# A change to a kernel

A Trainium2 kernel in raw Bass. Each change is traced through the code before it is run; then its result is given, and at the end why.

## The inputs

From the reference program:

~~~python
D_MODEL = 1024
BATCH = 1
SEQ = 256
DEPTH = 2
HEAD_DIM = 64
A_HEADS = 8
A_KV_RANK = 128
IDX_HEADS = 4
IDX_DIM = 64
IDX_TOPK_MAX = 256
B_HEADS = 8
C_HEADS = 16
MOBA_BLOCK = 256
MOBA_TOPK = 3
Q_BLOCK = 128
D_FF = -(-8 * D_MODEL // (3 * 256)) * 256
DEEPNORM_ALPHA = (2 * DEPTH) ** 0.25
DEEPNORM_BETA = (8 * DEPTH) ** -0.25
EVEN_IN = A_HEADS * HEAD_DIM + A_KV_RANK + IDX_HEADS * IDX_DIM + IDX_DIM + IDX_HEADS + 3 * B_HEADS * HEAD_DIM
ODD_IN = 3 * C_HEADS * HEAD_DIM
NEG = -1e30
kernel_name = "hybrid_dsa_stickbreak_moba_deepnorm"
_drawn_inputs = setup_inputs
def setup_inputs(seed: int = 0) -> dict:
    key = jax.random.key(seed)
    ks = jax.random.split(key, 16)
    n_even = (DEPTH + 1) // 2
    n_odd = DEPTH // 2
    f32 = jnp.float32
    nrm = lambda k, shp, s: jax.random.normal(k, shp, f32) * s
    return {
        "x": jax.random.normal(ks[0], (BATCH, SEQ, D_MODEL), f32),
        "even_w_in": nrm(ks[1], (n_even, D_MODEL, EVEN_IN), D_MODEL ** -0.5),
        "even_kv_norm": 1.0 + nrm(ks[2], (n_even, A_KV_RANK), 0.05),
        "even_w_uk": nrm(ks[3], (n_even, A_HEADS, HEAD_DIM, A_KV_RANK), A_KV_RANK ** -0.5),
        "even_w_uv": nrm(ks[4], (n_even, A_HEADS, A_KV_RANK, HEAD_DIM), A_KV_RANK ** -0.5),
        "even_w_out": nrm(ks[5], (n_even, D_MODEL, D_MODEL), D_MODEL ** -0.5 * DEEPNORM_BETA),
        "odd_w_in": nrm(ks[6], (n_odd, D_MODEL, ODD_IN), D_MODEL ** -0.5),
        "odd_w_out": nrm(ks[7], (n_odd, D_MODEL, D_MODEL), D_MODEL ** -0.5 * DEEPNORM_BETA),
        "ln_mix_g": 1.0 + nrm(ks[8], (DEPTH, D_MODEL), 0.05),
        "ln_mix_b": nrm(ks[9], (DEPTH, D_MODEL), 0.02),
        "ffn_gate": nrm(ks[10], (DEPTH, D_MODEL, D_FF), D_MODEL ** -0.5),
        "ffn_up": nrm(ks[11], (DEPTH, D_MODEL, D_FF), D_MODEL ** -0.5),
        "ffn_down": nrm(ks[12], (DEPTH, D_FF, D_MODEL), D_FF ** -0.5 * DEEPNORM_BETA),
        "ln_ffn_g": 1.0 + nrm(ks[13], (DEPTH, D_MODEL), 0.05),
        "ln_ffn_b": nrm(ks[14], (DEPTH, D_MODEL), 0.02),
    }
def setup_inputs(seed=0):
    import zlib
    import numpy as np
    out = dict(_drawn_inputs(seed))
    spreads = {}
    factors = {'even_kv_norm': 8.0}
    for name, (base, spread) in spreads.items():
        noise = np.random.default_rng([zlib.crc32(name.encode()), seed]).standard_normal(out[name].shape)
        drawn = base * np.exp(spread * noise) if base else spread * noise
        out[name] = __import__('jax').numpy.asarray(drawn.astype(out[name].dtype))
    for name, factor in factors.items():
        out[name] = (out[name] * factor).astype(out[name].dtype)
    return out
~~~

## The kernel

This version passes the check below. Parts that the changes do not touch are left out, as marked.

~~~python
from contextlib import ExitStack
import concourse.bass as bass
from concourse import mybir
F32 = mybir.dt.float32
F32R = mybir.dt.float32r
ALU = mybir.AluOpType
ACT = mybir.ActivationFunctionType
AX_X = mybir.AxisListType.X
P = 128
D = 1024
S = 256
KT = D // P
# ... lines 13 to 19 left out
ALPHA = (2 * 2) ** 0.25
LN_EPS, RMS_EPS = 1e-5, 1e-6
CW = 2048
HW = CW // 2
RING, RAW = 6, 2
# ... lines 25 to 38 left out
TRI = 3 * P
def build(nc, x, xT, stream, w_uk, w_uv, kv_norm, ln_rows, consts, out):
    with ExitStack() as ctx:
        def sb(name, shape, dt=F32):
            return ctx.enter_context(nc.sbuf_tensor(name, shape, dt))
        def sem(name):
            return ctx.enter_context(nc.semaphore(name))
# ... lines 46 to 58 left out
        grow = qT[:, 0:4, :].rearrange("p k s -> p (k s)")
        brow = qT[:, 4:8, :].rearrange("p k s -> p (k s)")
        prob = sb("prob", [P, 4, TRI])
# ... lines 62 to 70 left out
        bank = [ctx.enter_context(nc.psum_tensor(f"bank{b}", [P, 512], F32)) for b in range(8)]
# ... lines 72 to 81 left out
        first = kT[:].rearrange("p k s -> p (k s)")
        FIRST = [slice(i * CW // 2, (i + 1) * CW // 2) for i in range(2)]
        QUARTER = [slice(i * CW // 4, (i + 1) * CW // 4) for i in range(4)]
# ... lines 85 to 94 left out
        stats = small[:, 104:140].rearrange("p (t c) -> p t c", t=2)
        mv = small[:, 152:156].rearrange("p (t c) -> p t c", t=2)
# ... lines 97 to 100 left out
        raw_loaded = [[sem(f"raw_loaded{i}{j}") for j in range(2)] for i in range(RAW)]
        xT_loaded = [sem(f"xT_loaded{i}") for i in range(2)]
        first_loaded = [sem(f"first_loaded{i}") for i in range(2)]
        first_hi, first_lo = sem("first_hi"), sem("first_lo")
        dist_loaded = sem("dist_loaded")
        x_loaded, par_loaded, rows_loaded = sem("x_loaded"), sem("par_loaded"), sem("rows_loaded")
        whi_ready, wlo_ready, chunk_used = sem("whi_ready"), sem("wlo_ready"), sem("chunk_used")
        hThi_ready, hTlo_ready = sem("hThi_ready"), sem("hTlo_ready")
        proj_evac = sem("proj_evac")
        eps_set, zeros_set = sem("eps_set"), sem("zeros_set")
        widx_done, widx_ready = sem("widx_done"), sem("widx_ready")
        hThi0_ready, hTlo0_ready, hT0_ready = sem("hThi0_ready"), sem("hTlo0_ready"), sem("hT0_ready")
        craw_done, ff_turned = sem("craw_done"), sem("ff_turned")
        msq_ready, clnv_ready, crstd_ready, c_ready, ctr_done, cT_ready = (
            sem("msq_ready"), sem("clnv_ready"), sem("crstd_ready"), sem("c_ready"), sem("ctr_done"), sem("cT_ready"))
        dots_done, relu_done, idx_step, idx_masked, topk_step, dsel_ready = (
            sem("dots_done"), sem("relu_done"), sem("idx_step"), sem("idx_masked"), sem("topk_step"),
            sem("dsel_ready"))
        ukT_done, ukT_ready, kA_done, vA_done, kA_ready, vA_ready = (
            sem("ukT_done"), sem("ukT_ready"), sem("kA_done"), sem("vA_done"), sem("kA_ready"), sem("vA_ready"))
        scores_done, logits_done, max_done, probs_ready = (
            sem("scores_done"), sem("logits_done"), sem("max_done"), sem("probs_ready"))
        probT_done, probT_ready, pv_done = sem("probT_done"), sem("probT_ready"), sem("pv_done")
        rinv_ready, pnorm_ready, oThi_ready, oTlo_ready = (
            sem("rinv_ready"), sem("pnorm_ready"), sem("oThi_ready"), sem("oTlo_ready"))
        z_done, absz_ready, e_ready, l_ready, sp_ready, sp_masked, rem_done, a_exp, a_masked = (
            sem("z_done"), sem("absz_ready"), sem("e_ready"), sem("l_ready"), sem("sp_ready"), sem("sp_masked"),
            sem("rem_done"), sem("a_exp"), sem("a_masked"))
        acc_done, res_done, stat_done, mv_ready, lnv_ready, rstd_ready, norm_ready = (
            sem("acc_done"), sem("res_done"), sem("stat_done"), sem("mv_ready"), sem("lnv_ready"),
            sem("rstd_ready"), sem("norm_ready"))
        tr0_done, tr1_done, scaled = sem("tr0_done"), sem("tr1_done"), sem("scaled")
        gate_done, silu_ready, amul_ready, ahi_ready, alo_ready = (
            sem("gate_done"), sem("silu_ready"), sem("amul_ready"), sem("ahi_ready"), sem("alo_ready"))
# ... lines 135 to 140 stand in the diff
        SLOTS0 = 18
        FILL0 = [(4 + s // 2, s % 2) for s in range(12)] + [(10, 0), (11, 0), (10, 1), (11, 1), (12, 0), (12, 1)]
        Z_AT, R_AT, BV_AT = {0: 0, 5: 1, 8: 2, 11: 3}, {3: 0, 7: 1, 10: 2, 13: 3}, {5: 0, 10: 1, 12: 2, 15: 3}
        S_AT, T_AT, AV_AT = {5: 0, 8: 1, 11: 2, 13: 3}, {8: 0, 11: 1, 13: 2, 15: 3}, {10: 0, 12: 1, 15: 2, 16: 3}
        EARLY = (0, 5, 11)
        BOTH_AT = (10, 12)
        SLOTS1 = 22
        FILL1 = [(4 + s // 2, s % 2) for s in range(SLOTS1)]
        C_START = (0, 5, 10, 15)
        CS_AT = {u: r for r, u in enumerate(C_START)}
        CL_AT = {u + e: 2 * r + e for r, u in enumerate(C_START) for e in range(2)}
        CT_AT = {u + 4: r for r, u in enumerate(C_START)}
        CV_AT = {u + 5: r for r, u in enumerate(C_START)}
        USES = [(q, half) for q in range(2, 12) for half in range(2) if L1_WHAT[q][0] != "v" or half == 0]
        QK_TILES = [(q, half) for q, half in USES if L1_WHAT[q][0] != "v"]
        A_PAIRS, B_PAIRS, C_PAIRS = A_HEADS // 2, B_HEADS // 2, C_HEADS // 2
        PV = {}
        for s in range(SLOTS0):
            for kind, at in (("B", BV_AT), ("A", AV_AT)):
                if s in at:
                    PV[kind, at[s]] = len(PV)
        for j in range(C_PAIRS):
            PV["C", j] = len(PV)
        SOFT_PV = [PV["A", j] for j in range(A_PAIRS)] + [PV["C", j] for j in range(C_PAIRS)]
        LOOPS = (PAIRS - 3) // 2
        WARM = 11
        FF_SLOT = [t % 4 for t in range(FT - 2)] + [4, 5]
        TR_BANK = (4, 0, 4)
        def o_place(kind, j):
            if kind == "C":
# ... lines 171 to 178 left out
        def both_kts(s):
            return slice(AV_AT[s], 5 + BV_AT[s], 4 + BV_AT[s] - AV_AT[s])
# ... lines 181 to 196 left out
        def _(sp):
            half = (slice(0, HW), slice(HW, CW))
            sp.dma_start(first[:, FIRST[0]], stream[0][:, FIRST[0]]).then_inc(first_loaded[0], 16)
            for j in range(2):
                sp.dma_start(hT[:, 4 * j:4 * j + 4], xT[:, 4 * j:4 * j + 4]).then_inc(xT_loaded[j], 16)
            sp.dma_start(first[:, FIRST[1]], stream[0][:, FIRST[1]]).then_inc(first_loaded[1], 16)
# ... lines 203 to 208 left out
            def pairs_of_chunks(first, end):
                with sp.Fori(first // RAW, end // RAW) as i:
# ... lines 211 to 216 left out
            for c in range(L1_IN - 1, L1_OUT + 1):
                for j in range(2):
                    sp.wait_ge(wlo_ready, 2 * (c - RAW) + j - 1)
                    at = L1_IN + L1_ORDER[c - L1_IN] if L1_IN <= c < L1_OUT else c
                    sp.dma_start(raw[:, c % RAW, half[j]], stream[at][:, half[j]]).then_inc(raw_loaded[c % RAW][j], 16)
            pairs_of_chunks(L1_OUT + 1, CHUNKS)
            for t in range(2):
                for a in range(2):
                    cols = slice(a * 512, (a + 1) * 512)
                    sp.wait_ge(norm_ready, 12 + 2 * t + a + 1)
                    sp.dma_start(out[t][:, cols], h[:, t, cols]).then_inc(stored, 16)
            sp.wait_ge(stored, 64)
        @block.gpsimd
        def _(pool):
# ... lines 231 to 257 left out
            for n in range(4):
# ... lines 259 to 264 left out
                pool.dma_start(grow, ln_rows[n, 0].partition_broadcast(P)).then_inc(rows_loaded, 16)
                pool.dma_start(brow, ln_rows[n, 1].partition_broadcast(P)).then_inc(rows_loaded, 16)
                if n < 3:
                    for b in range(4):
                        part = (slice(None), slice(2 * b, 2 * b + 2), slice(0, P))
                        pool.wait_ge(hT0_ready, 4 * n + b + 1)
                        nc.gpsimd.tensor_tensor(hTlo[part], hT[part], hThi[part].bitcast(F32), ALU.subtract
                                                ).then_inc(hTlo0_ready, 1)
        @block.scalar
        def _(act):
# ... lines 275 to 313 left out
            def norm_rstd(n, t):
                k = 2 * n + t
                act.wait_ge(mv_ready, k + 1)
                nc.scalar.activation(lnv[:, t:t + 1], mv[:, t, 1:2], ACT.Ln, bias=eps[:, 0:1]).then_inc(lnv_ready, 1)
                act.wait_ge(lnv_ready, k + 1)
                nc.scalar.activation(rstd[:, t:t + 1], lnv[:, t:t + 1], ACT.Exp, scale=-0.5).then_inc(rstd_ready, 1)
            def norm(n):
# ... lines 321 to 323 left out
                for b in range(4):
                    part = (slice(None), slice(2 * b, 2 * b + 2), slice(0, P))
# ... lines 326 to 335 left out
            def first_quarter(i):
                act.wait_ge(first_loaded[i // 2], 16)
                nc.scalar.copy(whi[:, 0, QUARTER[i]], first[:, QUARTER[i]]).then_inc(first_hi, 1)
# ... lines 339 to 394 left out
            def fill_split_hi(c, half):
                if half == 0:
                    act.wait_ge(chunk_used, c - RING + 1)
                split_hi_half(c, half)
# ... lines 399 to 404 left out
                    if n >= 2:
                        act.wait_ge(sp_ready, n - 1)
                    nc.scalar.activation(e, bank[n % 2][:, 0:TRI], ACT.Abs).then_inc(absz_ready, 1)
                    act.wait_ge(absz_ready, n + 1)
                    nc.scalar.activation(e, e, ACT.Exp, scale=-1.0).then_inc(e_ready, 1)
                    act.wait_ge(e_ready, n + 1)
                    nc.scalar.activation(e, e, ACT.Ln, bias=1.0).then_inc(l_ready, 1)
            def stick_hi(m):
                act.wait_ge(sp_masked, 2 * m + 2)
                if m:
                    act.wait_ge(rem_done, 2 * m)
                nc.scalar.copy(sp_near(oThi), scratch[:, 2:4, 0:S]).then_inc(sphi_ready, 1)
                nc.scalar.copy(sp_far(oThi), scratch[:, 2:4, S:TRI]).then_inc(sphi_ready, 1)
            def stick_exp(m):
                for n in (2 * m, 2 * m + 1):
                    act.wait_ge(rem_done, n + 1)
                    if n >= 2:
                        act.wait_ge(pv_done, PV["B", m - 1] + 1)
                    nc.scalar.activation(stick[:, n % 2, :], bank[n % 2][:, 0:TRI], ACT.Exp).then_inc(a_exp, 1)
            def dsa_exp(j):
                exp_rows(2 * j)
                exp_rows(2 * j + 1)
            def values_hi(s):
                if s in BOTH_AT:
                    evac_both_hi(s)
                elif s in BV_AT:
                    evac_oT_hi("B", BV_AT[s])
                if s in AV_AT and s not in BOTH_AT:
                    evac_oT_hi("A", AV_AT[s])
            for s in range(SLOTS0):
# ... lines 435 to 445 stand in the diff
                    fill_split_hi(7 + s // 2, s % 2)
                if s == 16:
                    fill_split_hi(15, 1)
                if s in T_AT:
                    evac_probT(2 * T_AT[s])
                    evac_probT(2 * T_AT[s] + 1)
                if s in R_AT and s not in BOTH_AT:
                    stick_exp(R_AT[s])
                if s != 12:
                    values_hi(s)
                if s in R_AT and s in BOTH_AT:
                    stick_exp(R_AT[s])
                if s in Z_AT:
# ... lines 459 to 465 stand in the diff
                if s in Z_AT and s != 11:
                    stick_hi(Z_AT[s])
                if s in S_AT and s not in EARLY:
                    exp_rows(2 * S_AT[s] + 1)
            def ffn_rows(L, base):
                for t in range(2):
                    if t == 0:
                        act.wait_ge(rows_done, 2 * L + 1)
                    else:
                        act.wait_ge(chunk_used, base + 2)
                    if L:
                        act.wait_ge(amul_ready, FT * L)
                    nc.scalar.activation(sgate[:, :, t * P:(t + 1) * P], rows_bank(t)[:, :, 0], ACT.Silu
                                         ).then_inc(silu_ready, 1)
                    split_hi_half(base + 4, t)
                for t in range(2):
                    if t == 1:
                        split_hi(base + 5)
                    act.wait_ge(ff_turned, 2 * L + t + 1)
                    nc.scalar.copy(ahi[:, t, :], bank[4 + t][:, 0:S]).then_inc(ahi_ready, 1)
            def ffn_tile(L, c, t, i=0, more=1, ahi_first=False):
                n = FT * L + t + 4 * i
                m = n + 1 - 2 * (L + 1)
                act.wait_ge(gate_done, m)
                nc.scalar.copy(gful[:, t % 2], bank[tile_bank(t)][:, S:2 * S]).then_inc(glo_ready, 1)
                if more and not ahi_first:
                    split_hi(c + AHEAD, i)
                act.wait_ge(gsum_ready, m)
                act.wait_ge(amul_ready, n - 1)
                nc.scalar.activation(sgate[:, t % 2], gful[:, t % 2], ACT.Silu).then_inc(silu_ready, 1)
                act.wait_ge(chunk_used, c + 1 + RING * i)
# ... lines 497 to 501 left out
            def ffn(L):
# ... lines 503 to 513 left out
                for at in range(3):
                    more = c + at + AHEAD < CHUNKS
                    if at < 2:
                        ffn_tile(L, c + at, 4 + 4 * LOOPS + at, 0, more, at == 1)
                    elif more:
                        split_hi(c + at + AHEAD)
# ... lines 520 to 546 left out
            fill_split_hi(L1_IN + 1 + AHEAD, 0)
# ... lines 548 to 550 left out
            fill_split_hi(L1_IN + 1 + AHEAD, 1)
            fill_split_hi(L1_IN + 2 + AHEAD, 0)
            evac_l1(2, 1)
            fill_split_hi(L1_IN + 2 + AHEAD, 1)
            evac_l1(3, 0)
            split_hi_half(L1_IN + 3 + AHEAD, 0)
            for s in range(SLOTS1):
# ... lines 558 to 569 left out
                fill_split_hi(L1_IN + q + AHEAD, half)
# ... lines 571 to 580 left out
        def _(dve):
            def split_lo_half(c, j, i=0):
                cols = slice(j * HW, (j + 1) * HW)
                dve.wait_ge(whi_ready, 2 * c + j - 1 + 2 * RING * i)
                nc.vector.tensor_tensor(wlo[:, c % RING, cols], raw[:, c % RAW, cols],
                                        whi[:, c % RING, cols].bitcast(F32), ALU.subtract).then_inc(wlo_ready, 1)
            def split_lo(c, i=0):
                for j in range(2):
                    split_lo_half(c, j, i)
            def logits(n, slope, table):
# ... lines 591 to 594 left out
                nc.vector.scalar_tensor_tensor(out=p, in0=table, scalar=float(slope), in1=score_bank(n)[:, 0:TRI],
                                               op0=ALU.mult, op1=ALU.add).then_inc(logits_done, 1)
                dve.wait_ge(logits_done, n + 1)
                nc.vector.tensor_reduce(nmax[:, n % 4, 0:1], p[:, 0:P], AX_X, ALU.max, negate=True
                                        ).then_inc(max_done, 1)
                nc.vector.tensor_reduce(nmax[:, n % 4, 1:2], p[:, P:TRI], AX_X, ALU.max, negate=True
                                        ).then_inc(max_done, 1)
            def normalise(j):
                b = slice(2 * (j % 2), 2 * (j % 2) + 2)
                dve.wait_ge(probs_ready, 2 * j + 2)
                if j >= 2:
                    dve.wait_ge(pnorm_ready, 2 * j - 2)
                nc.vector.reciprocal(rinv[:, b], rsum[:, b]).then_inc(rinv_ready, 1)
                dve.wait_ge(rinv_ready, j + 1)
                for n in (2 * j, 2 * j + 1):
                    p = prob[:, n % 4]
                    nc.vector.tensor_scalar(p[:, 0:P], p[:, 0:P], rinv[:, n % 4, 0:1], None, ALU.mult)
                    nc.vector.tensor_scalar(p[:, P:TRI], p[:, P:TRI], rinv[:, n % 4, 1:2], None, ALU.mult
                                            ).then_inc(pnorm_ready, 1)
            def evac_oT_lo(kind, j):
                o, half, kt = o_place(kind, j)
                dve.wait_ge(oThi_ready, PV[kind, j] + 1)
                nc.vector.tensor_tensor(oTlo[:, kt, :], o[:, half * S:(half + 1) * S], oThi[:, kt, :].bitcast(F32),
                                        ALU.subtract).then_inc(oTlo_ready, 1)
            def evac_both_lo(s):
                dve.wait_ge(oThi_ready, PV["A", AV_AT[s]] + 1)
                nc.vector.tensor_tensor(oTlo[:, both_kts(s), :], bank[6][:].rearrange("p (k s) -> p k s", k=2),
                                        oThi[:, both_kts(s), :].bitcast(F32), ALU.subtract).then_inc(oTlo_ready, 2)
            def evac_moba_lo(r):
                pairs = slice(2 * r, 2 * r + 2)
                dve.wait_ge(oThi_ready, PV["C", 2 * r + 1] + 1)
                nc.vector.tensor_tensor(oTlo[:, pairs, :], o_place("C", 2 * r)[0][:].rearrange("p (k s) -> p k s", k=2),
# ... lines 627 to 632 stand in the diff
                    k = 2 * n + t
                    for a in range(2):
                        hh = h[:, t, a * 512:(a + 1) * 512]
                        if t and a and last:
                            dve.wait_ge(acc_done, 3 * n + 4)
                        elif t and a:
# ... lines 639 to 656 stand in the diff
                    dve.wait_ge(stat_done, 2 * k + parts)
# ... lines 658 to 668 stand in the diff
                                                       scalar=rstd[:, t:t + 1], in1=brow[:, cols], op0=ALU.mult,
                                                       op1=ALU.add).then_inc(norm_ready, 1)
                if n == 1:
                    split_lo_half(NORM_CHUNK[n] + AHEAD - 1, 1)
                if last:
                    return
                for b in range(4):
                    part = (slice(None), slice(2 * b, 2 * b + 2), slice(P, S))
                    dve.wait_ge(hThi_ready, 4 * (n + 1) + 2 * (b // 2) + 2)
                    nc.vector.tensor_tensor(hTlo[part], turned_pair(n, 1, b), hThi[part].bitcast(F32), ALU.subtract
                                            ).then_inc(hTlo_ready, 1)
                if n == 0:
                    split_lo_half(NORM_CHUNK[n] + AHEAD - 1, 1)
                split_lo(NORM_CHUNK[n] + AHEAD)
            def first_quarter(i):
                dve.wait_ge(first_hi, i - 1)
                nc.vector.tensor_tensor(wlo[:, 0, QUARTER[i]], first[:, QUARTER[i]],
                                        whi[:, 0, QUARTER[i]].bitcast(F32), ALU.subtract).then_inc(first_lo, 1)
            for b in range(4):
                dve.wait_ge(hThi_ready, b + 1)
                nc.vector.tensor_tensor(hTlo[:, 2 * b:2 * b + 2], hT[:, 2 * b:2 * b + 2],
                                        hThi[:, 2 * b:2 * b + 2].bitcast(F32), ALU.subtract).then_inc(hTlo_ready, 1)
            first_quarter(2)
            first_quarter(3)
            for c in range(1, AHEAD):
                split_lo(c)
            dve.wait_ge(widx_ready, 1)
            cols = (slice(0, P), slice(P, TRI))
            for i in range(I_HEADS):
                dve.wait_ge(relu_done, i + 1)
                for t in range(2):
                    w = wq_i[:, t, i:i + 1]
                    if i == 0:
                        op = nc.vector.tensor_scalar(idx[:, cols[t]], scratch[:, i, cols[t]], w, None, ALU.mult)
                    else:
                        dve.wait_ge(idx_step, 2 * i - 1 + t)
                        op = nc.vector.scalar_tensor_tensor(out=idx[:, cols[t]], in0=scratch[:, i, cols[t]],
                                                            scalar=w, in1=idx[:, cols[t]], op0=ALU.mult,
                                                            op1=ALU.add)
# ... lines 708 to 710 left out
            for t in range(2):
                nc.vector.scalar_tensor_tensor(out=cn[:, t], in0=craw[:, t], scalar=rstd[:, t:t + 1], in1=kvrow[:],
                                               op0=ALU.mult, op1=ALU.mult).then_inc(c_ready, 1)
            split_lo(4)
            def topk_round(r):
                for t in range(2):
                    if r:
                        dve.wait_ge(topk_step, 4 * r - 1 + t)
                    nc.vector.max(m8[:, t], idx[:, cols[t]]).then_inc(topk_step, 1)
                for t in range(2):
                    dve.wait_ge(topk_step, 4 * r + 1 + t)
                    nc.vector.match_replace(idx[:, cols[t]], m8[:, t], idx[:, cols[t]], TAKEN
# ... lines 723 to 728 left out
            topk_round(3)
            split_lo_half(6, 0)
            dve.wait_ge(vA_done, 1)
            for t in range(2):
                nc.vector.tensor_copy(v[:, t, 512:1024], bank[2 + t][:]).then_inc(vA_ready, 1)
            topk_round(4)
            def select():
                dve.wait_ge(topk_step, 4 * (TOPK // 8))
                nc.vector.tensor_scalar(dsel[:], idx, TAKEN / 1.5, MASKED, ALU.is_gt, ALU.mult
                                        ).then_inc(dsel_ready, 1)
                dve.wait_ge(dsel_ready, 1)
                nc.vector.tensor_tensor(dsel[:], dsel[:], dcaus, ALU.add).then_inc(dsel_ready, 1)
                dve.wait_ge(dsel_ready, 2)
            def stick_sum(m):
                for n in (2 * m, 2 * m + 1):
                    dve.wait_ge(l_ready, n + 1)
                    nc.vector.scalar_tensor_tensor(out=scratch[:, 2 + n % 2, :], in0=bank[n % 2][:, 0:TRI],
                                                   scalar=0.0, in1=scratch[:, n % 2, :], op0=ALU.max, op1=ALU.add
                                                   ).then_inc(sp_ready, 1)
            def stick_lo(m):
                for i, place in enumerate((sp_near, sp_far)):
                    dve.wait_ge(sphi_ready, 2 * m + i + 1)
                    nc.vector.tensor_tensor(place(oTlo), scratch[:, 2:4, (slice(0, S), slice(S, TRI))[i]],
                                            place(oThi).bitcast(F32), ALU.subtract).then_inc(splo_ready, 1)
            def values_lo(s):
                if s in BOTH_AT:
                    evac_both_lo(s)
                elif s in BV_AT:
                    evac_oT_lo("B", BV_AT[s])
# ... lines 758 to 769 stand in the diff
                    split_lo_half(15, 1)
                if s != 12:
                    values_lo(s)
                if s in S_AT:
                    for n in (2 * S_AT[s], 2 * S_AT[s] + 1):
                        logits(n, 2.0 ** (-8.0 * (n + 1) / A_HEADS), dsel[:])
                if s in Z_AT:
# ... lines 777 to 783 stand in the diff
                if s == 3:
                    select()
            def ffn_rows(L, base):
                for t in range(2):
                    toks = slice(t * P, (t + 1) * P)
                    dve.wait_ge(silu_ready, FT * L + t + 1)
                    if L:
                        dve.wait_ge(alo_ready, FT * L)
                    nc.vector.tensor_tensor(aful[:, :, toks], sgate[:, :, toks], rows_bank(t)[:, :, 1], ALU.mult
                                            ).then_inc(amul_ready, 1)
                    split_lo_half(base + 4, t)
                for t in range(2):
                    if t == 1:
                        split_lo(base + 5)
                    dve.wait_ge(ahi_ready, FT * L + t + 1)
                    nc.vector.tensor_tensor(alo[:, t, :], bank[4 + t][:, 0:S], ahi[:, t, :].bitcast(F32),
                                            ALU.subtract).then_inc(alo_ready, 1)
            def ffn_tile(L, c, t, i=0, more=1, alo_first=False):
                n = FT * L + t + 4 * i
                m = n + 1 - 2 * (L + 1)
                dve.wait_ge(glo_ready, m)
                nc.vector.tensor_tensor(gful[:, t % 2], bank[tile_bank(t)][:, 0:S], gful[:, t % 2], ALU.add
                                        ).then_inc(gsum_ready, 1)
                if more and not alo_first:
                    split_lo(c + AHEAD, i)
                dve.wait_ge(ulo_ready, m)
                nc.vector.tensor_tensor(uful[:, t % 2], bank[tile_bank(t) + 1][:, 0:S], uful[:, t % 2], ALU.add
                                        ).then_inc(usum_ready, 1)
                dve.wait_ge(silu_ready, n + 1)
                dve.wait_ge(usum_ready, m)
                dve.wait_ge(alo_ready, n - 1)
                nc.vector.tensor_tensor(aful[:, t % 2], sgate[:, t % 2], uful[:, t % 2], ALU.mult
                                        ).then_inc(amul_ready, 1)
                dve.wait_ge(ahi_ready, n + 1)
                nc.vector.tensor_tensor(alo[:, FF_SLOT[t], :], aful[:, t % 2], ahi[:, FF_SLOT[t], :].bitcast(F32),
                                        ALU.subtract).then_inc(alo_ready, 1)
                if more and alo_first:
                    split_lo(c + AHEAD, i)
            def ffn(L):
# ... lines 823 to 833 left out
                for at in range(3):
                    more = c + at + AHEAD < CHUNKS
                    if at < 2:
                        ffn_tile(L, c + at, 4 + 4 * LOOPS + at, 0, more, at == 1)
                    elif more:
                        split_lo(c + at + AHEAD)
            split_lo_half(NORM_CHUNK[0] + AHEAD - 1, 0)
# ... lines 841 to 843 left out
            def add_qk(q, half):
# ... lines 845 to 847 left out
                nc.vector.scalar_tensor_tensor(out=dst, in0=use_bank(q, half)[:, 0:S], scalar=float(scale), in1=dst,
                                               op0=ALU.mult, op1=ALU.add).then_inc(qk_evac, 1)
            split_lo(L1_IN + AHEAD)
            split_lo_half(L1_IN + 1 + AHEAD, 0)
            add_qk(2, 0)
            split_lo_half(L1_IN + 1 + AHEAD, 1)
            split_lo_half(L1_IN + 2 + AHEAD, 0)
            add_qk(2, 1)
            split_lo_half(L1_IN + 2 + AHEAD, 1)
            add_qk(3, 0)
            split_lo_half(L1_IN + 3 + AHEAD, 0)
            for s in range(SLOTS1):
# ... lines 860 to 862 left out
                if s == 0:
                    split_lo_half(L1_IN + 3 + AHEAD, 1)
# ... lines 865 to 873 left out
                split_lo_half(L1_IN + q + AHEAD, half)
# ... lines 875 to 878 left out
        def _(pe):
# ... lines 880 to 884 left out
            def cols_out(dst, slot, off, first=False):
                for k in range(KT):
                    if first and k % 2 == 0:
# ... lines 888 to 921 left out
            def rows_wide(n, t, slots, dst, turn=None):
                hi_ready, lo_ready, base = ((hThi0_ready, hTlo0_ready, 4 * (n - 1)) if t == 0 else
                                            (hThi_ready, hTlo_ready, 4 * n))
                toks = slice(t * P, (t + 1) * P)
                for k in range(KT):
                    cols = slice(k * S, (k + 1) * S)
                    if k % 2 == 0:
                        pe.wait_ge(hi_ready, base + k // 2 + 1)
                    mm(dst, hThi[:, k, toks], whi[:, slots, cols], start=(k == 0), stop=False)
                    mm(dst, hThi[:, k, toks], wlo[:, slots, cols], start=False, stop=False)
# ... lines 932 to 938 left out
            def proj_quarter(c, n, half, part, is_v):
                if half == 0 and part == 0:
                    chunk(c)
                    if n >= 2:
                        pe.wait_ge(proj_evac, n - 1)
                dst = bank[4 + n % 2][:, half * S:(half + 1) * S]
                for k in range(part * 4, part * 4 + 4):
                    for j, (w, a) in enumerate(HT_PASSES):
                        if is_v:
                            at, by = a[:, k, half * P:(half + 1) * P], w[:, c % RING, k * S:(k + 1) * S]
                        else:
                            at, by = w[:, c % RING, (half * KT + k) * P:(half * KT + k + 1) * P], a[:, k, :]
                        last = mm(dst, at, by, start=(k == 0 and j == 0), stop=(k == KT - 1 and j == 2))
                if half == 1 and part == 1:
                    last.then_inc(chunk_used, 1)
            def proj_half(c, n, half, is_v):
                if half == 0:
                    chunk(c)
                    if n >= 2:
                        pe.wait_ge(proj_evac, n - 1)
                dst = bank[4 + n % 2][:, half * S:(half + 1) * S]
                if is_v:
                    last = rows_out(dst, c % RING, half)
                else:
                    last = cols_out(dst, c % RING, half * KT * P)
                if half == 1:
                    last.then_inc(chunk_used, 1)
            def out_part(c, kts, t, a, start=False, stop=False, js=(0, 1)):
                for j in js:
                    for q, (w, o) in enumerate(AT_PASSES):
                        last = mm(bank[4 + 2 * t + a][:], o[:, kts[j], t * P:(t + 1) * P],
                                  w[:, c % RING, j * D + a * 512:j * D + (a + 1) * 512],
# ... lines 971 to 983 stand in the diff
                for t in range(2):
                    for a in range(2):
                        last = out_part(c, kts, t, a, start)
                last.then_inc(chunk_used, 1)
            def norm_transposes(n, t):
                for k in range(KT):
                    if k % 4 == 0:
                        pe.wait_ge(norm_ready, 4 * n + 2 * t + k // 4 + 1)
                    last = nc.tensor.transpose(bank[TR_BANK[n] + 2 * t + k // 4][:, (k % 4) * P:(k % 4 + 1) * P],
                                               h[:, t, k * P:(k + 1) * P], ident)
                    if k % 4 == 3:
                        last.then_inc(tr1_done if t else tr0_done, 1)
            def last_out(parts, n, rest=None):
                for c, kts, alos in parts:
                    chunk(c)
                    if alos:
                        pe.wait_ge(alo_ready, alos)
                    end = c == parts[-1][0]
                    for a in range(2):
                        last = out_part(c, kts, 0, a, stop=end)
                        if end:
# ... lines 1005 to 1013 stand in the diff
                                last.then_inc(acc_done, 1)
                        break
                    if rest:
                        last = out_part(*rest, 1, a)
                        if a == 1:
                            last.then_inc(chunk_used, 1)
                    for c, kts, _ in parts:
                        end = c == parts[-1][0]
                        if a == 1 and end:
                            out_part(c, kts, 1, a, js=(0,))
                            norm_transposes(n, 0)
                            last = out_part(c, kts, 1, a, stop=True, js=(1,))
                        else:
                            last = out_part(c, kts, 1, a, stop=end)
                        if a == 1:
                            last.then_inc(chunk_used, 1)
                    if a == 0:
                        last.then_inc(acc_done, 1)
            def transpose_probs(n):
                pe.wait_ge(pnorm_ready, n + 1)
                if n >= A_HEADS:
                    if n % 4 == 0 and n > A_HEADS:
                        pe.wait_ge(probT_ready, n)
                elif n % 2 == 0:
                    pe.wait_ge(probT_ready, n)
                    if n == A_HEADS - 2:
                        pe.wait_ge(a_exp, B_HEADS)
                elif n < A_HEADS - 2:
                    pe.wait_ge(oTlo_ready, n)
                for b in range(3):
# ... lines 1044 to 1046 left out
            def score_pair(j, q_at, k_at):
                for t in range(2):
                    for e in range(2):
                        rows = slice(DH * e, DH * e + DH)
# ... lines 1051 to 1077 left out
            for k in range(KT):
                if k % 4 == 0:
                    pe.wait_ge(xT_loaded[k // 4], 16)
                mm(bank[4][:, 0:S], first[:, k * P:(k + 1) * P], hT[:, k, :], start=(k == 0), stop=(k == KT - 1))
# ... lines 1082 to 1140 left out
            def stick_scores(m):
# ... lines 1142 to 1144 left out
                for e in range(2):
                    rows = slice(DH * e, DH * e + DH)
                    mm(bank[e][:, 0:S], kT[rows, m, 0:P], qT[rows, m, :], start=True, stop=False,
                       skip_group_check=True)
                for e in range(2):
                    rows = slice(DH * e, DH * e + DH)
# ... lines 1151 to 1193 left out
            def fill_l0(c, half, part, js=(0, 1)):
# ... lines 1195 to 1197 left out
                kts, pair = L0_KTS[c]
# ... lines 1199 to 1209 left out
                if (c, half) != (12, 1):
                    last = out_part(c, kts, half, part, c == 10, js=js)
                    if half == 1 and part == 1:
                        last.then_inc(chunk_used, 1)
            def visit_l0(s):
# ... lines 1215 to 1225 left out
                if s in Z_AT:
                    stick_scores(Z_AT[s])
# ... lines 1228 to 1236 left out
            for s in range(SLOTS0):
                if s in EARLY:
                    visit_l0(s)
                fill_l0(*FILL0[s], 0, js=(0,) if s == 12 else (0, 1))
                if s not in EARLY:
# ... lines 1242 to 1263 left out
            def ffn(L, n):
                base = L0_FFN if L == 0 else L1_FFN
                chunk(base + 1)
                two = slice(base % RING, base % RING + 2)
                rows_wide(2 * L + 1, 0, two, bank[0][:], turn=n).then_inc(rows_done, 1)
                rows_wide(2 * L + 1, 1, two, bank[1][:]).then_inc(chunk_used, 2)
                def four_tiles(i, first=False):
                    for j in range(2):
                        c = base + 4 + 3 * j
                        down(L, c, j, i, first and j == 0)
# ... lines 1274 to 1283 left out
                four_tiles(0, first=True)
# ... lines 1285 to 1294 left out
            both = slice((L1_IN + 1) % RING, L1_IN % RING + 1, RING - 1)
# ... lines 1296 to 1306 left out
            def fill_in(q, half, part):
# ... lines 1308 to 1320 left out
                else:
                    dst = use_bank(q, half)
                    at = half * KT * P
                    for k in (range(6), range(6, KT))[part]:
                        mm(dst[:], whi[:, c % RING, at + k * P:at + (k + 1) * P],
                           hTs[:, k].rearrange("p j s -> p (j s)"), start=(k == 0), stop=False)
                    if part == 1:
                        for k in range(KT):
                            last = mm(dst[:, 0:S], wlo[:, c % RING, at + k * P:at + (k + 1) * P], hThi[:, k, :],
# ... lines 1330 to 1381 left out
def _blocks(w, cols):
    return w[:, cols].reshape(KT, P, -1).transpose(1, 0, 2)
def _tiles(w, start, n):
    import numpy as np
    return np.stack([_blocks(w, slice(start + P * j, start + P * (j + 1))) for j in range(n)], 1)
def _rows(w, kt):
    return w[kt * P:(kt + 2) * P].reshape(2, P, -1).transpose(1, 0, 2)
def weight_stream(w_in0, w_out0, w_in1, w_out1, gate, up, down):
# ... lines 1390 to 1393 left out
    def add(*parts):
        chunks.append(np.concatenate([p.reshape(P, -1) for p in parts], 1))
    keys = np.concatenate([w_in0[:, ki:ki + DH + I_HEADS], w_in0[:, ki:ki + DH - I_HEADS]], 1)
    add(_tiles(keys, 0, 1), _blocks(w_in0, slice(ckv, ckv + P)))
    add(_tiles(w_in0, qi, 2))
    add(_tiles(w_in0, 0, 2))
    add(_tiles(w_in0, 256, 2))
    for g in range(2):
        add(_tiles(w_in0, qb + S * g, 2))
        add(_tiles(w_in0, kb + S * g, 2))
        add(_blocks(w_in0, slice(vb + S * g, vb + S * (g + 1))))
    def out_rows(w):
        for q in range(4):
            add(_rows(w, 2 * q))
    def ffn(L):
        def gu(t):
            add(_tiles(gate[L], t * P, 1), _tiles(up[L], t * P, 1))
        for t in range(2):
            cols = slice(t * P, (t + 1) * P)
            add(np.concatenate([_blocks(gate[L], cols), _blocks(up[L], cols)], 2))
        for p in range(1, PAIRS):
            gu(2 * p)
            gu(2 * p + 1)
            if p < PAIRS - 2:
                add(_rows(down[L], 2 * (p - 1)))
        for p in range(PAIRS - 3, PAIRS):
            add(_rows(down[L], 2 * p))
    out_rows(w_out0)
    ffn(0)
    for g in range(4):
        if g == 0:
            add(_blocks(w_in1, slice(2 * D, 2 * D + S)))
        add(_tiles(w_in1, S * g, 2))
        add(_tiles(w_in1, D + S * g, 2))
        if g > 0:
            add(_blocks(w_in1, slice(2 * D + S * g, 2 * D + S * (g + 1))))
# ... lines 1430 to 1440 left out
def kernel(**inputs):
# ... lines 1442 to 1461 left out
    for k in arrays:
        arrays[k] = np.ascontiguousarray(arrays[k])
        ap[k] = nc.dram_tensor(k, arrays[k].shape, mybir.dt.from_np(arrays[k].dtype), kind="ExternalInput").ap()
# ... lines 1465 to 1470 left out
~~~

## The check

Each version is built for the chip and then run in the instruction-level simulator with its race detector on. The run must end, and the outputs must be finite and agree with the reference within bounds. A version can fail by a data race, a semaphore race, a deadlock, NaN or inf, wrong values, a read of memory that it has not written, or a refusal by the build. The simulator fills memory that was never written with NaN and refuses most reads of bytes that still belong to an earlier tile.

## Change 1, to the kernel above

~~~diff
--- before.py
+++ after.py
@@ -135,6 +135,7 @@
         glo_ready, ulo_ready, gsum_ready, usum_ready = (
             sem("glo_ready"), sem("ulo_ready"), sem("gsum_ready"), sem("usum_ready"))
         sphi_ready, splo_ready, tri_ready = sem("sphi_ready"), sem("splo_ready"), sem("tri_ready")
+        moved = sem("moved")
         stored, rows_done = sem("stored"), sem("rows_done")
         qk_done, qk_lo, qk_evac = sem("qk_done"), sem("qk_lo"), sem("qk_evac")
         block = ctx.enter_context(nc.Block())
@@ -435,11 +436,11 @@
                 if s and s <= 12 and s % 2 == 0:
                     evac_l0(3 + s // 2)
                 if s == 12:
-                    stick_hi(Z_AT[s - 1])
-                if s == 12:
                     exp_rows(2 * S_AT[s - 1])
                     values_hi(s)
+                    stick_hi(Z_AT[s - 1])
                     exp_rows(2 * S_AT[s - 1] + 1)
+                    fill_split_hi(12, 1)
                 elif s - 1 in EARLY and s - 1 in S_AT:
                     dsa_exp(S_AT[s - 1])
                 if s not in EARLY and s < 17:
@@ -459,7 +460,7 @@
                     stick_chain(Z_AT[s])
                 if s == 0:
                     split_hi_half(6, 1)
-                if s in EARLY:
+                if s in EARLY and s != 11:
                     fill_split_hi(7 + s // 2, s % 2)
                 elif s in S_AT:
                     exp_rows(2 * S_AT[s])
@@ -627,6 +628,7 @@
                                         oThi[:, pairs, :].bitcast(F32), ALU.subtract).then_inc(oTlo_ready, 2)
             def norm(n):
                 last = n == 3
+                quarter = bank[2][:, 0:S]
                 if n == 0:
                     dve.wait_ge(x_loaded, 16)
                 for t in range(2):
@@ -639,18 +641,20 @@
                             dve.wait_ge(chunk_used, NORM_CHUNK[n] + 1)
                         else:
                             dve.wait_ge(acc_done, 3 * n + 2 * t + a + 1)
-                        nc.vector.scalar_tensor_tensor(out=hh, in0=hh, scalar=ALPHA, in1=bank[4 + 2 * t + a][:],
+                        if t and a and last:
+                            hh = hh[:, 0:S]
+                        nc.vector.scalar_tensor_tensor(out=hh, in0=hh, scalar=ALPHA,
+                                                       in1=bank[4 + 2 * t + a][:, 0:hh.shape[1]],
                                                        op0=ALU.mult, op1=ALU.add).then_inc(res_done, 1)
                         dve.wait_ge(res_done, 2 * k + a + 1)
+                        nc.vector.bn_stats(stats[:, t, 6 * a:6 * a + 6], hh).then_inc(stat_done, 1)
                         if t and a and last:
-                            nc.vector.bn_stats(stats[:, t, 6:12], hh[:, 0:S]).then_inc(stat_done, 1)
                             dve.wait_ge(chunk_used, NORM_CHUNK[n] + 1)
-                            nc.vector.tensor_tensor(hh[:, S:2 * S], hh[:, S:2 * S], bank[2][:, 0:S], ALU.add
-                                                    ).then_inc(res_done, 1)
-                            dve.wait_ge(res_done, 2 * k + 3)
-                            nc.vector.bn_stats(stats[:, t, 12:18], hh[:, S:2 * S]).then_inc(stat_done, 1)
-                        else:
-                            nc.vector.bn_stats(stats[:, t, 6 * a:6 * a + 6], hh).then_inc(stat_done, 1)
+                            nc.vector.bn_stats(stats[:, t, 12:18], quarter).then_inc(stat_done, 1)
+                        if last and t == 0 and a == 0:
+                            nc.vector.scalar_tensor_tensor(out=quarter, in0=h[:, 1, 3 * S:4 * S], scalar=ALPHA,
+                                                           in1=bank[7][:, S:2 * S], op0=ALU.mult, op1=ALU.add
+                                                           ).then_inc(moved, 1)
                         if n == 1 and t == 1 and a == 0:
                             split_lo_half(NORM_CHUNK[n] + AHEAD - 1, 0)
                     parts = 3 if last and t else 2
@@ -658,11 +662,17 @@
                     nc.vector.bn_aggr(mv[:, t], stats[:, t, 0:6 * parts]).then_inc(mv_ready, 1)
                     dve.wait_ge(mv_ready, k + 1)
                     dve.wait_ge(rows_loaded, 32 * (n + 1))
+                    if last and t:
+                        for at, src in ((slice(0, 3 * S), h[:, 1, 0:3 * S]), (slice(3 * S, 4 * S), quarter)):
+                            nc.vector.scalar_tensor_tensor(out=h[:, 1, at], in0=src, scalar=mv[:, 1, 0:1],
+                                                           in1=grow[:, at], op0=ALU.subtract, op1=ALU.mult
+                                                           ).then_inc(scaled, 1)
                     for a in range(2):
                         cols = slice(a * 512, (a + 1) * 512)
-                        nc.vector.scalar_tensor_tensor(out=h[:, t, cols], in0=h[:, t, cols], scalar=mv[:, t, 0:1],
-                                                       in1=grow[:, cols], op0=ALU.subtract, op1=ALU.mult
-                                                       ).then_inc(scaled, 1)
+                        if not (last and t):
+                            nc.vector.scalar_tensor_tensor(out=h[:, t, cols], in0=h[:, t, cols],
+                                                           scalar=mv[:, t, 0:1], in1=grow[:, cols],
+                                                           op0=ALU.subtract, op1=ALU.mult).then_inc(scaled, 1)
                         dve.wait_ge(rstd_ready, k + 1)
                         dve.wait_ge(scaled, 2 * k + a + 1)
                         nc.vector.scalar_tensor_tensor(out=h[:, t, cols], in0=h[:, t, cols],
@@ -758,12 +768,14 @@
                 if s in AV_AT and s not in BOTH_AT:
                     evac_oT_lo("A", AV_AT[s])
             for s in range(SLOTS0):
+                if s == 12:
+                    values_lo(s)
                 if s - 1 in Z_AT:
                     stick_lo(Z_AT[s - 1])
-                if s == 12:
-                    values_lo(s)
                 if s - 1 in S_AT:
                     normalise(S_AT[s - 1])
+                if s == 12:
+                    split_lo_half(12, 1)
                 if s and s not in EARLY and s < 17:
                     split_lo_half(7 + s // 2, s % 2)
                 if s == 16:
@@ -777,7 +789,7 @@
                     stick_sum(Z_AT[s])
                 if s == 0:
                     split_lo_half(6, 1)
-                if s in EARLY:
+                if s in EARLY and s != 11:
                     split_lo_half(7 + s // 2, s % 2)
                 if s < 3:
                     topk_round(5 + s)
@@ -971,13 +983,13 @@
                                   start=(start and q == 0 and j == 0), stop=(stop and q == 2 and j == 1),
                                   skip_group_check=True)
                 return last
-            def out_half(c, kts, half, first, end):
+            def out_half(c, kts, half, end):
                 dst = (bank[7], bank[2])[half][:, 0:S]
                 for j in range(2):
                     for q, (w, o) in enumerate(AT_PASSES):
                         at = j * D + 512 + half * S
                         last = mm(dst, o[:, kts[j], P:S], w[:, c % RING, at:at + S],
-                                  start=(half == 1 and first and q == 0 and j == 0), stop=(end and q == 2 and j == 1),
+                                  start=False, stop=(end and q == 2 and j == 1),
                                   skip_group_check=True)
                 return last
             def out_chunk(c, kts, start=False):
@@ -1005,9 +1017,10 @@
                             last.then_inc(acc_done, 1)
                 for a in range(2):
                     if a == 1 and n == 3:
+                        pe.wait_ge(moved, 1)
                         for half in range(2):
                             for c, kts, _ in parts:
-                                last = out_half(c, kts, half, c == parts[0][0], c == parts[-1][0])
+                                last = out_half(c, kts, half, c == parts[-1][0])
                                 if half == 1:
                                     last.then_inc(chunk_used, 1)
                             if half == 0:
~~~

### Trace

1. The hunks, in order.
 - A new semaphore `moved`.
 - ACT at s == 12: `stick_hi` now follows `values_hi`, and `fill_split_hi(12, 1)` is added.
 - ACT slot tail: the `if s in EARLY` branch gains `and s != 11`, ahead of an `elif`.
 - `norm`: `quarter = bank[2][:, 0:S]`.
 - Residual for n = 3: a seed is written to bank 2, and the statistics are taken straight from it.
 - Scale stage for n = 3, t = 1: split 768/256, touching `h`, `grow`, bank 2 and `scaled`.
 - DVE at s == 12: `values_lo` comes before `stick_lo`, and `split_lo_half(12, 1)` is added.
 - DVE slot tail: `and s != 11`.
 - PE `out_half`: loses its `first` argument and its start flag.
 - PE `last_out`: waits for `moved`.

2. `moved`: is the wait met by one ordered increment? DVE increments it once, at n = 3, t = 0, a = 0, after waiting `acc_done` >= 10. PE waits `moved` >= 1 after both t = 0 halves and after bank 6. `acc_done` 10 comes from the first of these, so there is no cycle.

3. ACT at s == 12. The dictionaries give Z_AT[11] = 3 and S_AT[11] = 2. The branch now runs `exp_rows(4)`, `values_hi(12)`, `stick_hi(3)`, `exp_rows(5)`, then the split (12,1). The general branch follows with (13,0), since 7 + 12//2 = 13. The split order (12,0) at s = 10, (12,1), (13,0) is kept, provided that (12,1) no longer runs at s = 11.

4. ACT slot tail, run by hand. The lines are `if s in EARLY and s != 11: fill_split_hi(...)` and `elif s in S_AT: exp_rows(2 * S_AT[s])`.
 - s = 0: first branch.
 - s = 5: first branch; the `elif` is skipped.
 - s = 8: `elif`, giving `exp_rows(2)`; the later `s not in EARLY` line gives `exp_rows(3)`.
 - s = 11: the first test is now false, and 11 is a key of S_AT, so the `elif` runs `exp_rows(4)`.
 Previously s = 11 took the first branch and never reached the `elif`. The question is whether the call at s = 12 was taken away in exchange. It was not: `exp_rows(2 * S_AT[s - 1])` with s = 12 is `exp_rows(4)` again, a printed line. Row 4 is therefore exponentiated twice, while row 5 is exponentiated once.

5. What the extra call does to counts. `normalise(j)` waits `probs_ready` >= 2*j + 2, so the passing code gives one increment per `exp_rows`. The body of `exp_rows` is left out, but that threshold together with `dsa_exp` calling it twice fixes the rate. Rows 0 to 3 bring the count to 4. Row 4 at s = 11 makes 5 and row 4 again at s = 12 makes 6. Row 5 makes 7.

6. Does anything else hold `normalise(2)` until row 5 is done? On DVE at s = 12 the order is `values_lo(12)`, `stick_lo(3)`, `normalise(2)`. `values_lo` waits on `oThi_ready`, incremented by ACT in `values_hi(12)`. `stick_lo` waits `sphi_ready` 7 and 8, incremented in `stick_hi(3)`. Both ACT steps precede `exp_rows(5)`. Then `probs_ready` >= 6 is already met. For j = 2, `pnorm_ready` >= 2 is an old DVE count. No printed wait orders `exp_rows(5)` before it.

7. The accesses that meet. `nc.vector.reciprocal(rinv[:, b], rsum[:, b])` has b = 0:2 and reads the sums of rows 4 and 5. Row 5's sums, slot 5 % 4 = 1, come from the exponential on ACT. The following `tensor_scalar` rewrites `prob[:, 1]`, which the same exponential reads and writes. Nothing printed orders the DVE accesses after ACT's. The architecture page of the Trainium skill says engines run in parallel and synchronise only through semaphores, so this is a real unordered pair, on `rsum` and `prob` slot 1. Row 4's second pass also replaces exp(x - m) by an exponential of that result, with values wrong as well. Later waits are reached one increment early: for j = 3, a threshold of 8 is met by row 6 rather than row 7.

8. Could a hang come first? The added ACT call at s = 11 needs the row 4 maxima. DVE issues `logits(4)` at s = 11 before `stick_sum(3)`, and PE puts its s = 11 visit before the fill. ACT has already issued `stick_chain(3)`. No cycle appears in the printed lines; extra increments only make `>=` waits easier.

9. DVE slot tail. `if s in EARLY and s != 11: split_lo_half(...)` is followed by an independent `if s < 3`, so no `elif` fires here. The (12,1) split runs once, at s = 12, before (13,0). DVE's counts match ACT's split order.

10. Bank 2 seed. DVE reads `h[:, 1, 3S:4S]` and `bank[7][:, S:2S]` and writes bank 2; only one input is from PSUM. PE's earlier bank 7 work precedes the matmul that raises `acc_done` to 10, and matmuls complete in program order. Meanwhile PE is on banks 5 and 6, and enters 7 and 2 only after `moved`. With start = False, the PSUM page of the Trainium skill says a matmul adds to engine-written data where the written bit is set. An earlier gate tile's columns 0:S appear to leave it set; the lines of `tile_bank` and its matmuls are left out, so that rests open.

11. Statistics and scale. `stat_done` reaches 2*7 + 3 = 17 as before. `res_done` loses its extra increment together with its only printed waiter. `scaled` for k = 7: the 768-column op gives 15 and covers columns 0:512, and the quarter op gives 16, needed for a = 1. Reads of bank 2 follow the `chunk_used` wait. This part closes.

12. Ranking. The duplicate `exp_rows(4)` follows from literal constants. It releases `normalise(2)` one row early and leaves DVE and ACT unordered on `rsum` and `prob`, a pair the race detector should meet at slot 12, well before output comparison could show wrong values. The bank 2 bits are a lesser, later doubt. The forecast is a data race.

Verdict before the run: it fails with a data race (chance of passing: 4 in 100).

### Result

The version failed with a data race.

~~~text
RaceCondition: Single-core race (core 0)
READ(prob) without proper synchronization with prior op WRITE(prob) which is Activation instruction #106, but this READ is only synchronized with Activation instructions through #104.
Prior Instruction I-569 : ACT Activation wait:S[rinv_ready]>=1 out=[dt.float32@prob_set:[[1536, 128], [1, 128]], dt.float32@small_set+8:[[192, 128], [1, 1]]] in=[dt.float32@prob_set:[[1536, 128], [1, 128]], dt.float32@small_set:[[192, 128], [1, 1]], 1, 0] func=ActivationFunctionType.Exp 
Current Instruction I-575 : ACT Activation wait:S[rinv_ready]>=1 out=[dt.float32@prob_set:[[1536, 128], [1, 128]], dt.float32@small_set+8:[[192, 128], [1, 1]]] in=[dt.float32@prob_set:[[1536, 128], [1, 128]], dt.float32@small_set:[[192, 128], [1, 1]], 1, 0] func=ActivationFunctionType.Exp 
~~~

## Trying a fix

Step 4 found it: I-569 and I-575 are the same in-place `Exp` on `prob` slot 0, row 4, issued by `exp_rows(4)` at s = 11 and again at s = 12. The detector meets this ACT-to-ACT pair first. A repair must keep slot 11 out of the `elif`.

~~~diff
--- before.py
+++ after.py
@@ -463,5 +463,5 @@
                 if s in EARLY and s != 11:
                     fill_split_hi(7 + s // 2, s % 2)
-                elif s in S_AT:
+                elif s in S_AT and s not in EARLY:
                     exp_rows(2 * S_AT[s])
                 if s in Z_AT and s != 11:
~~~

Slot 11 now runs neither branch, slot 5 keeps its split, and slots 8 and 13 keep their calls, so each row is exponentiated once and `probs_ready` reaches 6 only after row 5. The splits stay in the order (12,0), (12,1), (13,0). The remaining risk is the seeded bank 2: with `start=False` its columns 0:S need their written bits set by an earlier gate tile, whose matmuls are left out. That is likely but not shown. Chance of passing: 82 in 100.

The patched version passed the check.

The pass confirms that the duplicate call was the fault the check met. It also settles, in the simulator, the forecast's doubt about bank 2; the patched version was not run on a chip. The patch cures the fault and gives up nothing of the change. "A repair must keep slot 11 out of the `elif`" is too strong: dropping `exp_rows(2 * S_AT[s - 1])` at s == 12 would also leave one call (not run).

## Why change 1 failed

The deciding rule comes from the message: a read needs synchronisation with the prior write, even on one engine. Before the change, s = 11 took the first branch, which kept the `elif` from running.

By the code a chip would be harmed too (not run): row 4 would be exponentiated twice, and its extra `probs_ready` increment would release `normalise` one row early, whether or not the reported pair is timed badly.

The trace in hindsight. Step 4 decided it. Step 12 expected the race detector to meet the DVE and ACT pair, but the reported pair is ACT against ACT. Step 7 saw the second pass over row 4 only as wrong values and missed that race.

Its DVE pair on slot 1 is likely but not reported, and rests on the left-out body of `exp_rows`. The patched version lacks it: row 5 again brings `probs_ready` to 6.

The patched version's pass settles, for the simulator only, step 10's open doubt about the written bits of bank 2, and bears out step 11. It says nothing on step 8, since it lacks the added call; the failing run's message, which reaches the second pass over row 4, shows only that the added call did not block ACT.

To carry over. When a condition with an `elif` behind it is narrowed, run the excluded value through the rest of the chain and count its calls. If an in-place operation is then issued twice, check for an unordered pair on its own engine as well as across engines.
